# A change to a kernel

A Trainium2 kernel in Tile. Each change is traced through the code before it is run; then its result is given, and at the end why.

## The inputs

From the reference program:

~~~python
D_MODEL = 1024
BATCH = 1
SEQ = 2048
DEPTH = 1
CHUNK = 64
MEM_LEN = 256
FOX_HEADS = 8
FOX_HEAD_DIM = 64
FOX_WIDTH = FOX_HEADS * FOX_HEAD_DIM
POOL_WIDTH = D_MODEL - FOX_WIDTH
POOL_WINDOWS = (2, 4, 8, 16)
POOL_GROUPS = len(POOL_WINDOWS)
POOL_GROUP_DIM = POOL_WIDTH // POOL_GROUPS
IN_COLS = 3 * FOX_WIDTH + POOL_WIDTH + FOX_HEADS
MEM_HEADS = 4
MEM_HEAD_DIM = 128
MEM_WIDTH = MEM_HEADS * MEM_HEAD_DIM
D_FF = ((-(-8 * D_MODEL // 3) + 255) // 256) * 256
Q_BLOCK = 128
EPS = 1e-6
kernel_name = "fox_pool_hybrid_encoder"
_drawn_inputs = setup_inputs
def setup_inputs(seed: int = 0) -> dict:
    key = jax.random.key(seed)
    ks = jax.random.split(key, 24)
    f32 = jnp.float32
    D = D_MODEL
    def nrm(k, shape, fan_in):
        return jax.random.normal(k, shape, f32) * (fan_in ** -0.5)
    def gain(k, shape):
        return 1.0 + 0.05 * jax.random.normal(k, shape, f32)
    return {
        "x": jax.random.normal(ks[0], (BATCH, SEQ, D), f32),
        "mem": jax.random.normal(ks[1], (BATCH, MEM_LEN, D), f32),
        "g_mix": gain(ks[2], (DEPTH, D)),
        "w_in": nrm(ks[3], (DEPTH, D, IN_COLS), D),
        "b_forget": 3.0 + 0.5 * jax.random.normal(ks[4], (DEPTH, FOX_HEADS), f32),
        "g_q_fox": gain(ks[5], (DEPTH, FOX_HEAD_DIM)),
        "g_k_fox": gain(ks[6], (DEPTH, FOX_HEAD_DIM)),
        "w_pool": nrm(ks[7], (DEPTH, POOL_GROUPS, POOL_GROUP_DIM, POOL_GROUP_DIM), POOL_GROUP_DIM),
        "pool_scale": gain(ks[8], (DEPTH, POOL_WIDTH)),
        "w_out": nrm(ks[9], (DEPTH, D, D), D),
        "g_mem_q": gain(ks[10], (DEPTH, D)),
        "g_mem_kv": gain(ks[11], (DEPTH, D)),
        "w_mem_q": nrm(ks[12], (DEPTH, D, MEM_WIDTH), D),
        "w_mem_kv": nrm(ks[13], (DEPTH, D, 2 * MEM_WIDTH), D),
        "g_q_mem": gain(ks[14], (DEPTH, MEM_HEAD_DIM)),
        "g_k_mem": gain(ks[15], (DEPTH, MEM_HEAD_DIM)),
        "w_mem_out": nrm(ks[16], (DEPTH, MEM_WIDTH, D), MEM_WIDTH),
        "g_ffn": gain(ks[17], (DEPTH, D)),
        "w_gate_up": nrm(ks[18], (DEPTH, D, 2 * D_FF), D),
        "w_down": nrm(ks[19], (DEPTH, D_FF, D), D_FF),
    }
def setup_inputs(seed=0):
    import zlib
    import numpy as np
    out = dict(_drawn_inputs(seed))
    spreads = {}
    factors = {'g_q_fox': 6.075,
     'g_k_fox': 5.966,
     'g_mem_q': 8.0,
     'g_mem_kv': 8.0,
     'g_q_mem': 8.0,
     'g_k_mem': 8.0,
     'g_ffn': 8.0}
    for name, (base, spread) in spreads.items():
        noise = np.random.default_rng([zlib.crc32(name.encode()), seed]).standard_normal(out[name].shape)
        drawn = base * np.exp(spread * noise) if base else spread * noise
        out[name] = __import__('jax').numpy.asarray(drawn.astype(out[name].dtype))
    for name, factor in factors.items():
        out[name] = (out[name] * factor).astype(out[name].dtype)
    return out
~~~

## The kernel

This version passes the check below. Parts that the changes do not touch are left out, as marked.

~~~python
from contextlib import ExitStack
import concourse.bass as bass
import concourse.tile as tile
from concourse import mybir
from concourse.masks import make_identity
from concourse._compat import with_exitstack
F32 = mybir.dt.float32
F32R = mybir.dt.float32r
AF = mybir.ActivationFunctionType
ALU = mybir.AluOpType
AX = mybir.AxisListType
PSUM = bass.MemoryType.PSUM
DRAM = bass.MemoryType.DRAM
P = 128
S = 2048
D = 1024
KD = D // P
NT = S // P
H = 8
DH = 64
FOXW = H * DH
POOLW = D - FOXW
NG = 4
MEM = 256
MH = 4
MW = MH * P
FF = 2816
NF = FF // P
EPS = 1e-6
BIG = 3.0e38
QKVF = 3 * FOXW + H
ZB = QKVF // 4
@with_exitstack
def block_kernel(ctx: ExitStack, tc: tile.TileContext, x, xT, memT, cols, rows, w_qkvf, w_p, w_pool, w_out,
                 w_mem_q, w_mem_kv, w_mem_out, w_gu, w_down, g_ffn_row, out):
    nc = tc.nc
    EN = mybir.EngineType
    in_order = lambda *more: tc.manual_schedule(engines={EN.PE, *more})
    act, dve, pool, pe, sp = nc.scalar, nc.vector, nc.gpsimd, nc.tensor, nc.sync
    def opened(stack, name, bufs=1, **kw):
# ... lines 41 to 46 stand in the diff
        (sh, sl), (mh, ml) = st, mv
        pe.matmul(ps, lhsT=sh, rhs=mh, start=first, stop=False, skip_group_check=goes_on)
        pe.matmul(ps, lhsT=sh, rhs=ml, start=False, stop=False, skip_group_check=goes_on)
        pe.matmul(ps, lhsT=sl, rhs=mh, start=False, stop=last, skip_group_check=goes_on)
    def rsqrt(outp, ms, inv_n=None):
        if inv_n is not None:
            pool.tensor_scalar(out=ms, in0=ms, scalar1=inv_n, scalar2=EPS, op0=ALU.mult, op1=ALU.add)
        else:
            pool.tensor_scalar(out=ms, in0=ms, scalar1=EPS, scalar2=None, op0=ALU.add)
        n = ms.shape[-1]
        pool.tensor_tensor(out=outp, in0=ms, in1=mhalf[:, :n], op=ALU.pow)
    cst = opened(ctx, "cst")
    dr = opened(ctx, "dr", space=DRAM)
    colt = cst.tile([P, 32], F32, name="colt")
    sp.dma_start(colt[:], cols)
    rowt = cst.tile([P, 200], F32, name="rowt")
    g_mix, g_mem_q, g_mem_kv = (colt[:, 8 * i:8 * i + 8] for i in range(3))
    pscale, gq_mem, gk_mem = colt[:, 24:28], colt[:, 28:29], colt[:, 29:30]
    gqf, gkf, bfor = rowt[:, 0:64], rowt[:, 64:128], rowt[:, 128:136]
    pinv = rowt[:, 136:200].rearrange("p (g t) -> p g t", g=NG)
    ident = cst.tile([P, P], F32, name="ident")
    make_identity(nc, ident[:])
    ones = cst.tile([P, P], F32, name="ones")
    pool.memset(ones[:], 1.0)
    gffn = cst.tile([P, KD], F32, name="gffn")
    mhalf = cst.tile([P, 16], F32, name="mhalf")
    pool.memset(mhalf[:], -0.5)
    gqs = cst.tile([P, 2, DH], F32, name="gqs")
    identr = cst.tile([P, P], F32R, name="identr")
    gqm = cst.tile([P, 1], F32, name="gqm")
    def more_constants():
        dve.tensor_copy(identr[:], ident[:])
        dve.tensor_scalar(out=gqs[:, 0, :], in0=gqf, scalar1=-(DH ** -0.5), scalar2=None, op0=ALU.mult)
        dve.tensor_copy(gqs[:, 1, :], gkf)
        dve.tensor_scalar(out=gqm[:], in0=gq_mem, scalar1=P ** -0.5, scalar2=None, op0=ALU.mult)
    rstd = cst.tile([P, NT], F32, name="rstd")
    fl = cst.tile([P, H, NT], F32, name="fl")
    qkT = [dr.tile([4, P, S], F32, name=f"qkT{n}") for n in range(2 * H // 4)]
    vd = dr.tile([H, P, NT, P], F32, name="vd")
    cd = dr.tile([P, P], F32, name="cd")
    ld = [dr.tile([P, 4], F32, name=f"ld{n}") for n in range(4 * H)]
    mkvd = dr.tile([4, P, 1024], F32, name="mkvd")
    catT = [dr.tile([FOXW, 512], F32, name=f"catT{n}") for n in range(4)]
    h1d = [dr.tile([P, D], F32, name=f"h1d{n}") for n in range(NT)]
    h2d = [dr.tile([P, D], F32, name=f"h2d{n}") for n in range(NT)]
    xTk = xT.rearrange("(k p) t -> p k t", p=P)
    B = 256
    hps = ExitStack()
    hpa = opened(hps, "hpa")
    def slab(n, pl=None, dt=F32):
        n = ("qs", "kh", "kl", "cb")[n]
        return (pl or hpa).tile([P, S], dt, tag=n, name=n, bufs=1)
    xstack, lstack = ExitStack(), ExitStack()
    zp = opened(lstack, "zp")
    xp = opened(xstack, "xp", side="right")
    class Slots:
        def __init__(self, pl, shape, name, n):
            self.pl, self.shape, self.name = pl, shape, name
            self.free = list(range(n))
        def take(self, dt):
            n = self.free.pop(0)
            return n, self.pl.tile(self.shape, dt, tag=f"{self.name}{n}", name=f"{self.name}{n}", bufs=1)
    xsl = Slots(xp, [P, 2, B], "xl", 9)
    xlow = []
    def x_load(b, src=xTk, qs=range(4)):
        while len(xlow) > 4:
            xsl.free.append(xlow.pop(0))
        tiles = []
        for q in qs:
            n, raw = xsl.take(F32)
            sp.dma_start(raw[:], src[:, 2 * q:2 * q + 2, b * B:(b + 1) * B])
            tiles.append((n, raw))
        return tiles
    def x_split(tiles, part=None, qs=range(4)):
        for q in qs:
# ... lines 122 to 124 left out
            if part is not None:
                sq = xp.tile([P, 2, B], F32, tag="xsq", name="xsq", bufs=2)[:] if q else part
                act.activation(sq, raw[:], AF.Square, scale=1.0 / 32.0)
                if q:
                    pool.tensor_tensor(out=part, in0=part, in1=sq, op=ALU.add)
            m, lo = xsl.take(F32R)
            sub_hi(lo[:], raw[:], hi[:])
            xsl.free.append(n)
            xlow.append(m)
            tiles[q] = hi, lo
    def x_part(tiles, k):
        return tuple(t_[:, k % 2] for t_ in tiles[k // 2])
    def x_parts(tiles):
        return tuple(zip(*(x_part(tiles, k) for k in range(KD))))
    def split_gain(hi, lo, raw, gain):
        act.activation(hi, raw, AF.Copy, scale=gain)
        dve.scalar_tensor_tensor(out=lo, in0=raw, scalar=gain, in1=f(hi), op0=ALU.mult, op1=ALU.subtract)
    def split(hi, lo, raw, gain=None, eng=None):
        if gain is None:
            act.copy(hi, raw)
            sub_hi(lo, raw, hi, eng)
        else:
            split_gain(hi, lo, raw, gain)
# ... lines 148 to 152 left out
    with ExitStack() as c0:
# ... lines 154 to 177 left out
        def load_kv(k):
            wk[k] = w_in_hi(k, F32)[:, :2 * MW]
            sp.dma_start(wk[k], w_mem_kv[k * P:(k + 1) * P, :])
        def split_kv(k):
            t_ = slab(k % 3, dt=F32R)
            hi, lo = t_[:, :2 * MW], t_[:, 2 * MW:]
            w_ = MW if k == 0 else 2 * MW
            for c in range(0, 2 * MW, w_):
                split(hi[:, c:c + w_], lo[:, c:c + w_], wk[k][:, c:c + w_], g_mem_kv[:, k:k + 1])
            return hi, lo
        def load_w_in(k):
            n, raw = wsl.take(F32) if k < KD - 1 else (None, slab(3))
            w_raw[k] = n, raw[:, :QKVF]
            sp.dma_start(w_raw[k][1], w_qkvf[k * P:(k + 1) * P, :])
        def split_w_in(k):
# ... lines 193 to 195 left out
            split(whi[k][:], wlo[k][:], raw, g_mix[:, k:k + 1])
            wsl.free.append(n)
# ... lines 198 to 209 left out
        for k in range(KD):
# ... lines 211 to 213 left out
            elif k < 4:
                x_split(mt, mpart[:], (k,))
            wh, wl = split_kv(k)
            if k == 0:
                act.activation(mpart[:], raw[:], AF.Square, scale=1.0 / 32.0)
# ... lines 219 to 221 left out
            for m in range(2):
                ms_ = slice(m * P, (m + 1) * P)
                for a in range(2):
                    as_ = slice(a * MW, (a + 1) * MW)
# ... lines 226 to 228 left out
            if k == 1:
                sp.dma_start(rowt[:], rows.partition_broadcast(P))
# ... lines 231 to 242 left out
        sp.dma_start(gffn[:], g_ffn_row.rearrange("(k p) -> p k", p=P))
        mks_ = [slab(n, dt=F32R)[:].rearrange("p (a c) -> p a c", a=2) for n in (2, 0)]
        mkv = [t_[:, a] for t_ in mks_ for a in range(2)]
        mkh, mkl = (t_.rearrange("p (h m) -> p h m", h=MH) for t_ in mkv[:2])
        mvh, mvl = (t_.rearrange("p (m c) -> p m c", m=2) for t_ in mkv[2:])
        mks, msk = ([zp.tile([P, MH, P], F32, tag="st", name="mks", bufs=4) for _ in range(2)] for _ in range(2))
        for m in range(2):
            act.activation(mks[m][:].rearrange("p h d -> p (h d)"), kv[m][0][:], AF.Copy, scale=mr[:, m:m + 1])
            split_gain(mvh[:, m], mvl[:, m], kv[m][1][:], mr[:, m:m + 1])
        for n in range(2, 4):
            sp.dma_start(mkvd[n], f(mkv[n]))
# ... lines 254 to 263 left out
        def mem_keys():
            for m in range(2):
                tp = tpp.tile([P, MH, P], F32, tag="tp", name="tp", bufs=3)
                for h in range(MH):
                    pe.transpose(tp[:, h], mks[m][:, h], ident[:])
                ms_ = slice(m * P, (m + 1) * P)
                split_gain(mkh[:, :, ms_], mkl[:, :, ms_], tp[:], gk_mem)
            for n in range(2):
                sp.dma_start(mkvd[n], f(mkv[n]))
        with ExitStack() as c1:
            zpp = opened(xstack, "zpp", space=PSUM)
            def project(i, j, hs, ls, ns, k_outer=False):
                zps = {n: zpp.tile([P, ZB], F32, tag="z", name="zps", bufs=4) for n in ns}
                ts = slice(j * P, (j + 1) * P)
                for k, n in ([(k, n) for k in range(KD) for n in ns] if k_outer else [(k, n) for n in ns for k in range(KD)]):
                    sl = slice(n * ZB, (n + 1) * ZB)
                    mm3(zps[n][:], (hs[k][:, ts], ls[k][:, ts]), (whi[k][:, sl], wlo[k][:, sl]), k == 0, k == KD - 1)
                return zps
            def scaled(i, zps):
                z = slab(i % 2)
                for n in zps:
                    act.activation(z[:, n * ZB:(n + 1) * ZB], zps[n][:], AF.Copy, scale=rstd[:, i:i + 1])
# ... lines 286 to 292 left out
            def normed_heads(i, z):
                vq = slab(3)
                vr = vq[:, :1024].bitcast(F32R).rearrange("p (h a d) -> p h a d", h=H, a=2)
                zv = z[:, 1024:1536].rearrange("p (h d) -> p h d", h=H)
                act.copy(vr[:, :, 0, :], zv)
                sub_hi(vr[:, :, 1, :], zv, vr[:, :, 0, :])
                sp.dma_start(vd[:, :, i, :].rearrange("h p c -> p h c"), vq[:, :1024].rearrange("p (h c) -> p h c", h=H))
# ... lines 300 to 302 left out
                act.activation(qn, z[:, :1024], AF.Square, scale=0.125)
                ms = zp.tile([P, 2 * H], F32, tag="zms", name="zms", bufs=2)
                dve.tensor_reduce(out=ms[:], in_=qf, axis=AX.X, op=ALU.add)
                rq = zp.tile([P, 2 * H], F32, tag="zrq", name="zrq", bufs=2)
                rsqrt(rq[:], ms[:])
                return z, qn, rq
            def gained_heads(z, qn, rq):
                qf = qn.rearrange("p (h d) -> p h d", d=DH)
                qa = qn.rearrange("p (a h d) -> p a h d", a=2, h=H)
                dve.tensor_tensor(out=qf, in0=z[:, :1024].rearrange("p (h d) -> p h d", d=DH),
                                  in1=rq[:].unsqueeze(2).to_broadcast([P, 2 * H, DH]), op=ALU.mult)
                dve.tensor_tensor(out=qa, in0=qa, in1=gqs[:].unsqueeze(2).to_broadcast([P, 2, H, DH]),
                                   op=ALU.mult)
            def head_parts(z, qn, rq):
                qf = qn.rearrange("p (h d) -> p h d", d=DH)
                zr = slab(2, dt=F32R)[:].rearrange("p (h a d) -> p h a d", h=2 * H, a=2)
# ... lines 319 to 324 left out
            def to_heads(i, zr, qs):
                for q in qs:
                    st = zp.tile([P, 4, P], F32, tag="st", name="st", bufs=4)
                    tp = tpp.tile([P, 4, P], F32, tag="tp", name="tp", bufs=3)
                    for e in range(4):
                        pe.transpose(tp[:, e, :].bitcast(F32R),
                                     zr[:, 4 * q + e].rearrange("p a d -> p (a d)"), identr[:])
                    act.copy(st[:], tp[:])
                    sp.dma_start(qkT[q][:, :, i * P:(i + 1) * P].rearrange("h p t -> p h t"), st[:])
# ... lines 334 to 343 left out
            def load_w_p(k):
# ... lines 345 to 350 left out
                sp.dma_start(w_raw[k], w_p[k * P:(k + 1) * P, :])
            def split_w_p(k):
                split(wph[k][:], wpl[k][:], w_raw[k], g_mix[:, k:k + 1])
            def stat_diag(b):
                diag = xp.tile([P, 2, B], F32, tag="xsq", name="diag", bufs=2)[:, 0].rearrange("p (j t) -> p j t", j=2)
                for j in range(2):
                    dve.tensor_scalar(out=diag[:, j], in0=ident[:], scalar1=rstd[:, 2 * b + j:2 * b + j + 1],
# ... lines 358 to 378 left out
            def cumulated():
                HN = H * NT
# ... lines 381 to 387 left out
                act.activation(e[:], e[:], AF.Exp)
                act.activation(e[:], e[:], AF.Ln, bias=ones[:, 0:1], scale=1.0)
                dve.tensor_tensor(out=e[:], in0=mn[:], in1=e[:], op=ALU.subtract)
                yield
                tots = pt.tile([P, H, NT], F32, name="tots")
                car = pt.tile([P, H, NT], F32, name="car")
# ... lines 394 to 405 left out
                pe.transpose(ctp[:], e[:], ident[:])
                dve.tensor_copy(mn[:], ctp[:])
                sp.dma_start(cd[:], mn[:])
# ... lines 409 to 412 left out
            for b in range(NB):
                hs, ls = x_parts(xt)
                for j in range(2):
# ... lines 416 to 418 left out
                    elif b < NPRE:
                        put_w_p(wp, b)
                        load_w_p(b)
                    elif b == NB - 1:
# ... lines 423 to 450 left out
                    elif b < NPRE:
# ... lines 452 to 468 left out
            sp.dma_start(raw_pool[:], w_pool.rearrange("g c d -> c g d"))
            x_split(xt, qs=range(2))
            wop_raw = []
            for g in range(NG):
                wop_raw.append(pt.tile([P, D], F32, tag="xr", name="wr", bufs=4))
                sp.dma_start(wop_raw[g][:], w_out[FOXW + g * P:FOXW + (g + 1) * P, :])
# ... lines 475 to 479 left out
    cdr = cd[:].rearrange("(h i) t -> h (i t)", h=H)
    def load_values(h):
        v = hp.tile([P, NT, P], F32R, tag="v", name="v", bufs=2)
        sp.dma_start(f(v[:]), vd[h])
        return v
    def load_head(h, pl, queue=sp):
        qs, kh, kl = (slab(n, pl, F32R) for n in range(3))
        cb = slab(3, pl)
# ... lines 488 to 491 left out
        queue.dma_start(cb[:], cdr[h].partition_broadcast(P))
        return qs, kh, kl, cb
    with xstack:
        def split_part(pl, raw, name):
            hi = pl.tile([P, 512], F32R, name=name + "h")
            lo = pl.tile([P, 512], F32R, name=name + "l")
            split(hi[:], lo[:], raw)
            return hi, lo
        wpool = split_part(wp2, raw_pool[:].rearrange("p a c -> p (a c)"), "wpool")
        wph2, wpl2 = (t_[:].rearrange("p (g d) -> p g d", g=NG) for t_ in wpool)
# ... lines 502 to 537 left out
        def out_pool(b, poh, pol):
            for j in range(2):
                i = 2 * b + j
                ts = slice(j * P, (j + 1) * P)
                if b < NB - 1:
                    xr = pt.tile([P, D], F32, tag="xr", name="xr", bufs=4)[:]
                    sp.dma_start(xr, x[i * P:(i + 1) * P, :])
                else:
                    xr = x_last[:, j]
                for a in range(2):
                    ps = tpp.tile([P, 512], F32, tag="tp", name="oo", bufs=3)
                    for g in range(NG):
                        mm3(ps[:], (poh[:, g, ts], pol[:, g, ts]), (wop[g, a][0][:], wop[g, a][1][:]),
                            g == 0, g == NG - 1)
                    as_ = slice(a * 512, (a + 1) * 512)
                    dve.tensor_tensor(out=xr[:, as_], in0=ps[:], in1=xr[:, as_], op=ALU.add)
                (pool if b < NB - 1 else sp).dma_start(h1d[i][:], xr)
        with in_order():
            mixed, mxs, pos, wop = {}, {}, {}, {}
            for n in range(NB + 3):
# ... lines 558 to 563 left out
                    if n + 1 < NB:
                        rbp = stat_bcast(diag)
                    project_p(hs, ls, zs, range(KD), range(2, 4))
                    if n + 1 < NB:
                        xt = x_load(n + 1)
                        x_split(xt)
                    pT = columns(n, zs, rb, pT)
                    if n + 1 < NB:
                        rb = stat_rows(rbp)
                    if n <= 3:
                        next(cum)
                if n + 1 < NB:
                    nxt = x_parts(xt)
                if n == 5:
                    head0 = load_head(0, hpa)
                if n == NB:
                    lstack.close()
                    hp = opened(hps, "hp")
                    x_last = hp.tile([P, 2, D], F32, tag="v", name="xr", bufs=2)
                    sp.dma_start(x_last[:], x[(NT - 2) * P:, :].rearrange("(j p) c -> p j c", p=P))
                    v0 = load_values(0)
                if n - 3 >= 0:
                    out_pool(n - 3, *pos.pop(n - 3))
                if 0 <= n - 2 < NB:
                    pos[n - 2] = pooled(*mxs.pop(n - 2))
                if 0 <= n - 1 < NB:
                    mxs[n - 1] = mixed_parts(mixed.pop(n - 1))
                if n == 0:
                    rb = stat_rows(stat_bcast(stat_diag(1)))
                if n + 2 < NB:
                    diag = stat_diag(n + 2)
                if n < NB:
                    mixed[n] = windows(n, pT)
                if n == 1:
                    for a in range(2):
                        for g in range(NG):
                            wop[g, a] = split_part(wq_, wop_raw[g][:, a * 512:(a + 1) * 512], f"wop{g}{a}")
    LEAD, LAG = 22, 3
    EX, X2, INV = 7, 2, 2
    BACK, SCALE = 22, 12
    SHARE = 8
    rest, last_parts = [], []
    hpb = opened(hps, "hpb")
    wof, wq, cats = {}, {}, {}
    def load_cat(i):
        c = (wdp.tile([P, NT, P], F32R, tag="wd", name="v", bufs=1) if i == 1 else
             hp.tile([P, NT, P], F32R, tag="v", name="v", bufs=2))
        cats[i] = c[:, :NG], c[:, NG:2 * NG], f(c[:, 2 * NG:3 * NG])
        sp.dma_start(cats[i][2], catT[i // 4][:, i % 4 * P:(i % 4 + 1) * P].rearrange("(k p) t -> p k t", p=P))
    def split_cat(i):
        hi, lo, raw = cats[i]
        dve.tensor_copy(hi, raw)
        sub_hi(lo, raw, hi)
    with ExitStack() as c0:
        spool = opened(c0, "spool")
        tpool = opened(c0, "tpool")
        sps = opened(c0, "sps", space=PSUM)
        tps = opened(c0, "tps", space=PSUM)
        aps = opened(c0, "aps", space=PSUM)
        due = []
        def later(n, fn):
            due.append([n, fn])
        def tick():
            for e_ in due:
                e_[0] -= 1
# ... lines 629 to 645 stand in the diff
                                   compare_op=ALU.is_ge, fill=BIG, base=q * P, channel_multiplier=1)
                mx = tpool.tile([P, 5], F32, tag="mx", name="mx", bufs=8)
                for c in range(b + 1):
                    w = min(512, n - 512 * c)
                    wn = max(256, w)
                    cs = slice(512 * c, 512 * c + w)
                    ps = sps.tile([P, 512], F32, tag="s", name="sps", bufs=3)
# ... lines 653 to 659 stand in the diff
                        if b:
# ... lines 661 to 669 stand in the diff
                    yield True
            later(EX + X2 + INV, lambda: inverse(unit))
        def inverse(unit):
            h, b = unit["u"]
            l = unit["l"]
            li = tpool.tile([P, 4], F32, tag="li", name="li", bufs=8)
            pool.tensor_tensor(out=li[:], in0=l[:, :, 0], in1=l[:, :, 1], op=ALU.add)
            dve.reciprocal(li[:], li[:])
            sp.dma_start(ld[4 * h + b], li[:])
            later(BACK, lambda: inverse_back(unit))
        def inverse_back(unit):
            h, b = unit["u"]
            unit["lb"] = lbs = tpool.tile([DH, 512], F32, tag="lbs", name="lbs", bufs=3)
            sp.dma_start(lbs[:], ld[4 * h + b].rearrange("t q -> (t q)").partition_broadcast(DH))
        def finish(unit, acc):
            h, b = unit["u"]
            fo = tpool.tile([DH, 512], F32, tag="fo", name="fo", bufs=3)
            act.copy(fo[:], acc[DH:, :])
            dve.tensor_tensor(out=fo[:], in0=acc[:DH, :], in1=fo[:], op=ALU.add)
            later(SCALE, lambda: scale(unit, fo))
        def scale(unit, fo):
            h, b = unit["u"]
            pool.tensor_tensor(out=fo[:].rearrange("p (q t) -> p q t", q=4), in0=fo[:].rearrange("p (q t) -> p q t", q=4),
                               in1=unit["lb"][:].rearrange("p (t q) -> p q t", q=4), op=ALU.mult)
            pool.dma_start(catT[b][h * DH:(h + 1) * DH, :], fo[:])
        nchunk = [0]
        def value_items(unit):
            h, b = unit["u"]
            v = unit["head"][4]
            nk = 4 * (b + 1)
            acc = aps.tile([P, 512], F32, tag="acc", name="acc", bufs=2)
            wait = []
            state = dict(n=0)
            def weighted(j, qa, ph, pl):
                for pm in (ph, pl):
                    state["n"] += 1
                    pe.matmul(acc[:, qa * P:], lhsT=v[:, j, :], rhs=pm[:, qa * P:], start=state["n"] == 1,
                              stop=state["n"] == 2 * nk)
            def step(flush=False):
                for e_ in list(wait):
                    e_[0] -= 1
                    if e_[0] < 0 or flush:
# ... lines 712 to 722 stand in the diff
                    for t_ in (ph, pl):
                        pool.memset(f(t_[:, qa * P:q0 * P]), 0.0)
                sl = slice(q0 * P, 512)
                nchunk[0] += 1
                lag = LAG
                if nchunk[0] % SHARE == 0 and 0 < j < nk - 4 and not (h == H - 1 and b >= 2):
                    lag += 2
                    pf = tpool.tile([P, 512], F32, tag="pf", name="pf", bufs=2)
                    act.copy(pf[:], tp[:])
                    pool.tensor_tensor(out=ph[:], in0=pf[:], in1=ones[:, 0:1].to_broadcast([P, 512]), op=ALU.mult)
                    sub_hi(pl[:], pf[:], ph[:], pool)
                else:
                    act.copy(ph[:, sl], tp[:, sl])
                    sub_hi(pl[:, sl], tp[:, sl], ph[:, sl])
# ... lines 737 to 742 stand in the diff
            later(2, drain)
        heads = {0: (*head0, v0)}
        units = [dict(u=(h, b)) for h in range(H) for b in range(NT // 4)]
        def halves(pl):
            t_ = [slab(n, pl, F32R) for n in range(4)]
            return [(t_[n // 4][:, n % 4 * 512:(n % 4 + 1) * 512], t_[2 + n // 4][:, n % 4 * 512:(n % 4 + 1) * 512])
                        for n in range(8)]
        def load_w_of():
            parts = halves(hpa)
            for n, (hi, lo) in enumerate(parts):
# ... lines 753 to 768 stand in the diff
                    if c < 3:
                        v = raw[:, n % 2 * 512:(n % 2 + 1) * 512]
                    else:
                        t_ = hp.tile([P, 512], F32, tag="cm", name="wqc", bufs=3)
                        sp.dma_start(t_[:], w_mem_q[n * P:(n + 1) * P, :])
                        v = t_[:]
                    job = lambda hi=hi, lo=lo, n=n, v=v: split(hi, lo, v, g_mem_q[:, n:n + 1])
                    if n < 4:
                        later(6 + 4 * n, job)
                    else:
                        (rest if c < 3 else last_parts).append(job)
        def all_scores():
            for un in units:
                h, b = un["u"]
                if b == 1 and h + 1 < H:
# ... lines 784 to 791 stand in the diff
            later(4, lambda: split_cat(0))
            load_w_q()
        def all_values():
            for un in units:
                yield from value_items(un)
        with in_order(EN.DVE, EN.Activation):
            sg, vg = all_scores(), all_values()
            lead, more = 0, True
            while True:
                if more and lead < LEAD:
                    n = next(sg, None)
                    more = n is not None
                    lead += more
                else:
                    n = next(vg, None)
                    if n is None:
                        break
                    lead -= 1
                tick()
            while due:
                tick()
            for job in rest:
                job()
    def turn(bank, src, n, hi, lo, gain=None):
        for q in range(0, n, 4):
            tp = bank()
            for e_ in range(4):
                pe.transpose(tp[:, e_], src[:, q + e_], ident[:])
            if gain is None:
                act.copy(hi(q), tp[:])
                sub_hi(lo(q), tp[:], hi(q))
            else:
                act.activation(hi(q), tp[:], AF.Copy, scale=gain)
                dve.scalar_tensor_tensor(out=lo(q), in0=tp[:], scalar=gain, in1=f(hi(q)), op0=ALU.mult,
                                         op1=ALU.subtract)
    FT = 512
    hTd = [dr.tile([KD, P, FT], F32, name=f"hTd{n}") for n in range(S // FT)]
    actd = [[dr.tile([P, FT], F32, name=f"act{t}b{n}") for n in range(S // FT)] for t in range(NF)]
    SLABS = ("x11", "x12", "s2", "s1")
    NK = NF // 2
    wsum = [{f"t{n}": dr.tile([P, FT], F32, name=f"wt{n}k{k}") for n in range(1, 5)} for k in range(NK)]
    act_sum = [[{f"s{n}": dr.tile([P, FT], F32, name=f"as{n}k{k}p{p_}") for n in range(1, 5)} for k in range(NK)]
               for p_ in range(2)]
    late_d = {op: [dr.tile([P, FT], F32, name=f"{op}d{j}") for j in range(4)] for op in ("s3", "s4")}
    ops = {}
    def slab_op(op):
        n = SLABS.index(op)
        hi, lo = (slab(2 * (n % 2) + c, (hpa, hpb)[n // 2], F32R) for c in range(2))
        ops[op] = [(hi[:, j * FT:(j + 1) * FT], lo[:, j * FT:(j + 1) * FT]) for j in range(4)]
    def token_ops(ps_, j, raw, names, eng=dve):
        x11, x12, x21, x22 = raw
        for n, x_ in enumerate(raw):
            sp.dma_start(x_, hTd[2 * ps_ + n // 2][j + 4 * (n % 2)])
        tt = lambda o, p_, q_, op, e_=dve: e_.tensor_tensor(out=o, in0=p_, in1=q_, op=op)
        def put(nm, v):
            if nm in names:
                split(*ops[nm][j], v)
            elif nm in late_d:
                pool.dma_start(late_d[nm][j][:], v)
        put("x11", x11)
        put("x12", x12)
        put("x22", x22)
        tt(x22, x21, x22, ALU.add)
        tt(x21, x11, x21, ALU.subtract, eng)
        yield
        tt(x11, x22, x11, ALU.subtract)
        put("s2", x11)
        put("s1", x22)
        put("s3", x21)
        tt(x12, x12, x11, ALU.subtract, eng)
# ... lines 862 to 864 left out
    def turn_normed(i, q, hn, tp, st):
        for e_ in range(4):
            pe.transpose(tp[:, e_], hn[:, e_ * P:(e_ + 1) * P], ident[:])
        dve.tensor_tensor(out=st[:], in0=tp[:], in1=gffn[:, q:q + 4].unsqueeze(2).to_broadcast([P, 4, P]), op=ALU.mult)
# ... lines 869 to 873 left out
    def word_pair():
        if not places:
            places.extend(range(8))
        t_ = pair_place(places.pop(0))
        return t_[:, 0], t_[:, 1]
    def weights_raw(t, pl, tag):
        raw = pl.tile([P, KD, 2, P], F32, tag=tag, name="graw", bufs=2 if tag == "v" else 1)
        sp.dma_start(raw[:], w_gu[t].rearrange("p (k a c) -> p k a c", k=KD, a=2))
        return raw
    def weight_ops(raw):
        b = {(kh, a): raw[:, 4 * kh:4 * kh + 4, a] for kh in range(2) for a in range(2)}
        quad = lambda v: v.rearrange("p (k c) -> p k c", k=4)
        sum_ = lambda n: quad(hp.tile([P, FT], F32, tag="cm", name=n, bufs=3)[:])
        w = {}
        def put(nm, v):
            w[nm] = hi, lo = word_pair()
            split(quad(hi), quad(lo), v)
# ... lines 891 to 910 left out
    with ExitStack() as c0:
# ... lines 912 to 916 left out
        def h1t(i):
            h1 = h1p.tile([P, D], F32, tag="h1", name="h1", bufs=6)
            sp.dma_start(h1[:], h1d[i][:])
# ... lines 920 to 927 left out
        def out_fox(i, a):
            h1, (hi, lo, _) = h1s[i], cats[i]
            ps = bigp.tile([P, 512], F32, tag="mm", name="mmps", bufs=2)
            for g in range(NG):
                mm3(ps[:], (hi[:, g], lo[:, g]), wof[g, a], g == 0, g == NG - 1)
            as_ = slice(a * 512, (a + 1) * 512)
            dve.tensor_tensor(out=h1[:, as_], in0=ps[:], in1=h1[:, as_], op=ALU.add)
        def transposed(src, n, hi, lo, gain=None, tag="tp"):
            turn(lambda: bigp.tile([P, 4, P], F32, tag=tag, name="tp2", bufs=2), src, n, hi, lo, gain)
        def query(h1):
            junk = ptp.tile([P, D], F32, tag="pm", name="junk", bufs=2)
            ms = tk.tile([P, 1], F32, tag="hms", name="hms", bufs=2)
            act.activation(junk[:], h1[:], AF.Square, scale=1.0 / 32.0, accum_out=ms[:])
# ... lines 941 to 947 left out
        def query_norm(r, hTh, hTl):
            ps = bigp.tile([P, 512], F32, tag="mm", name="mmps", bufs=2)
            for k in range(KD):
                mm3(ps[:], (hTh[:, k], hTl[:, k]), wq[k], k == 0, k == KD - 1)
            mq = hp.tile([P, MH, P], F32, tag="cm", name="mq", bufs=3)
            act.activation(mq[:].rearrange("p h d -> p (h d)"), ps[:], AF.Copy, scale=r[:])
            sq = hp.tile([P, MH, P], F32, tag="cm", name="mqsq", bufs=3)
# ... lines 955 to 966 left out
        def softmax(mqh, mql, late):
# ... lines 968 to 970 left out
            ng = tk.tile([P, MH], F32, tag="ng4", name="ng4", bufs=2)
            dve.tensor_reduce(out=ng[:], in_=sc[:], axis=AX.X, op=ALU.max, negate=True)
            pm = ptp.tile([P, MH, MEM], F32, tag="pm", name="pm", bufs=2)
            l4 = tk.tile([P, MH], F32, tag="l4", name="l4", bufs=2)
            for h in range(MH):
                act.activation(pm[:, h], sc[:, h], AF.Exp, bias=ng[:, h:h + 1], scale=1.0, accum_out=l4[:, h:h + 1])
# ... lines 977 to 980 left out
        def weights_tm(pm, pTh, pTl, j):
            ts = slice(j * P, (j + 1) * P)
            transposed(pm[:].rearrange("p h (m t) -> p (h m) t", m=2), 2 * MH,
                       lambda q: pTh[:].rearrange("p h m t -> p (h m) t")[:, q:q + 4, ts],
                       lambda q: pTl[:].rearrange("p h m t -> p (h m) t")[:, q:q + 4, ts], tag="mo" if j else "tp")
        def mem_values(pTh, pTl):
            moh, mol = (pair_place(n)[:].rearrange("p a (h t) -> p (a h) t", t=B) for n in (5, 6))
            for h2 in range(2):
                mo = bigp.tile([P, 2, B], F32, tag="mo", name="mops", bufs=2)
                for e_ in range(2):
                    h = 2 * h2 + e_
                    hs_ = slice(h * P, (h + 1) * P)
# ... lines 993 to 997 left out
        def mem_out(i, h1, mo, a):
            ts = slice((i % 2) * P, (i % 2 + 1) * P)
            as_ = slice(a * 512, (a + 1) * 512)
            ps = bigp.tile([P, 512], F32, tag="mm", name="mmps", bufs=2)
            for k in range(MH):
                mm3(ps[:], (mo[0][:, k, ts], mo[1][:, k, ts]), (wm[k, a][0][:], wm[k, a][1][:]),
                    k == 0, k == MH - 1)
            dve.tensor_tensor(out=h1[:, as_], in0=ps[:], in1=h1[:, as_], op=ALU.add)
            if a == 1:
# ... lines 1007 to 1011 left out
                act.activation(hn[:], h1[:], AF.Square, scale=1.0 / 32.0, accum_out=ms[:])
                r = tk.tile([P, 1], F32, tag="fr", name="fr", bufs=2)
                rsqrt(r[:], ms[:])
                act.activation(hn[:], h1[:], AF.Copy, scale=r[:])
                hns[i] = hn
        hns = {}
        def ffn_turn(i):
            hn = hns.pop(i)
            own = h1p.tile([P, KD, P], F32, tag="h1", name="hst", bufs=6) if i == NT - 5 else None
            for q in range(0, KD, 4):
                turn_normed(i, q, hn[:, q * P:(q + 4) * P], bigp.tile([P, 4, P], F32, tag="tp", name="tp2", bufs=2),
                            own[:, q:q + 4] if own is not None else hp.tile([P, 4, P], F32, tag="cm", name="hst", bufs=3))
# ... lines 1024 to 1028 left out
        with in_order(EN.SP):
# ... lines 1030 to 1040 left out
            mkh, mkl = (t_.rearrange("p (h m) -> p h m", h=MH) for t_ in mkv[:2])
            mvh, mvl = (t_.rearrange("p (m c) -> p m c", m=2) for t_ in mkv[2:])
            wm = {}
            for n in range(NT + 1):
# ... lines 1045 to 1055 left out
                if n < 2:
                    for e_ in range(2 * n, 2 * n + 2):
                        sp.dma_start(f(mkv[e_]), mkvd[e_])
                elif n < 4:
                    for h in range(2 * n - 4, 2 * n - 2):
                        for a in range(2):
                            wm[h, a] = hi, lo = [w4.tile([P, 512], F32R, name=f"wm{h}{a}{c}") for c in "hl"]
                            raw = hp.tile([P, 512], F32, tag="cm", name="wmr", bufs=3)
                            sp.dma_start(raw[:], w_mem_out[h * P:(h + 1) * P, a * 512:(a + 1) * 512])
                            split(hi[:], lo[:], raw[:])
# ... lines 1066 to 1088 left out
                elif i < NT:
# ... lines 1090 to 1094 left out
                elif i < NT:
# ... lines 1096 to 1113 left out
    with hps, ExitStack() as c0:
        fb = opened(c0, "ffb")
        fps = opened(c0, "fps", space=PSUM)
        last_pair.append(fb)
        temp = lambda n: fb.tile([P, FT], F32, tag="t", name=n, bufs=14)[:]
        bank = lambda n: fps.tile([P, FT], F32, tag=f"bk{n}", name=f"bk{n}", bufs=1)[:]
        OPS = ("x11", "x12", "s2", "s1", "s3", "s4", "x22")
# ... lines 1121 to 1124 left out
        def load_late(op):
            late_raw[op] = [temp("xr") for _ in range(4)]
            for j in range(4):
                sp.dma_start(late_raw[op][j], hTd[1][j + 4] if op == "x22" else late_d[op][j][:])
        def put_late(op):
            for j in range(4):
                split(*ops[op][j], late_raw[op][j])
        late_raw = {}
        def late_tile(i):
            halves = [temp("h2") for _ in range(2)]
            ms = fb.tile([P, 2], F32, tag="fms", name="fms", bufs=2)
            for a, hv in enumerate(halves):
                sp.dma_start(hv, h2d[i][:, a * FT:(a + 1) * FT])
                act.activation(bank(6 + a), hv, AF.Square, scale=1.0 / 32.0, accum_out=ms[:, a:a + 1])
# ... lines 1139 to 1141 left out
            for hv in halves:
                act.activation(hv, hv, AF.Copy, scale=r[:])
# ... lines 1144 to 1159 left out
        def load_down(k):
            down_raw[k] = raw = wdp.tile([P, 4, FT], F32, tag="wd", name="wdr", bufs=1)
            for c in range(2):
                sp.dma_start(raw[:, 2 * c:2 * c + 2],
                             w_down[:, (2 * k + c) * P:(2 * k + c + 1) * P, :].rearrange("a p c -> p a c"))
        def act_sums(ps_, k, blocks, names):
            to = lambda nm: act_sum[ps_][k][nm]
            for nm in names:
                p_, q_, op = dict(s3=("a11", "a21", ALU.subtract), s1=("a21", "a22", ALU.add),
                                  s2=("s1", "a11", ALU.subtract), s4=("a12", "s2", ALU.subtract))[nm]
# ... lines 1170 to 1172 left out
        def product(ps, wop, xop, first):
            for j in range(4):
                cs = slice(j * P, (j + 1) * P)
                mm3(ps, (wop[0][:, cs], wop[1][:, cs]), ops_now[xop][j], first and j == 0, j == 3, not first)
        def gate_up(ps_, between, follow, head, turned=0):
            prev = None
            blocks = {}
            for t in range(NF + 1):
                cur = None
                if t < NF:
# ... lines 1183 to 1187 left out
                    a, b, c = (bank(3 * ((t + turned) % 2) + n) for n in range(3))
                    cur = dict(t=t, w=w, a=a, b=b)
                    product(a, w["b11"], "x11", True)
                    s1 = temp("s1")
                    act.copy(s1, a)
# ... lines 1193 to 1196 left out
                if prev:
# ... lines 1198 to 1204 left out
                    if odd:
                        act_sums(ps_, k, blocks, ("s1", "s2"))
                if cur:
                    product(c, w["b21"], "x12", True)
                    dve.tensor_tensor(out=s1, in0=c, in1=s1, op=ALU.add)
                    act.activation(s1, s1, AF.Silu)
                    cur["s1"] = s1
                else:
                    next(follow)
                if prev:
                    product(prev["b"], prev["w"]["b22"], "s4", False)
                    dve.tensor_tensor(out=prev["s2"], in0=prev["b"], in1=prev["s2"], op=ALU.add)
                    dve.tensor_tensor(out=prev["s2"], in0=prev["s2"], in1=prev["s1"], op=ALU.mult)
# ... lines 1218 to 1220 left out
                if cur:
# ... lines 1222 to 1226 left out
                    product(b, w["t1"], "s1", True)
# ... lines 1228 to 1232 left out
        def down(ps_, between):
# ... lines 1234 to 1238 left out
            products = ((ad(0, 0), wd(0, 0), X, True, "11"), (ad(0, 1), wd(0, 1), Y, True, "11"),
                        (as_("s2"), ws("t2"), X, False, "12"), (as_("s1"), ws("t1"), Y, True, "22"),
# ... lines 1241 to 1244 left out
            for n, (xs, wsrc, banks, begins, to) in enumerate(products):
                ps = [bank(m) for m in banks] if begins else held[banks]
                if begins:
                    held = {**(held if n else {}), banks: ps}
                last = n == len(products) - 1
                place = lambda j: (slice((4 * (2 * ps_ + int(to[0]) - 1) + j) * P, (4 * (2 * ps_ + int(to[0]) - 1) + j + 1) * P),
                                   slice((int(to[1]) - 1) * FT, int(to[1]) * FT))
                def part(j, k, x, w):
                    mm3(ps[j], (x[0][:, j * P:(j + 1) * P], x[1][:, j * P:(j + 1) * P]), w,
                        begins and k == 0, k == NK - 1, not begins)
                def residual(j):
                    o = temp("o")
                    rows_, cs = place(j)
                    sp.dma_start(o, h2d[rows_.start // P][:, cs])
                    return o
                def take(j, fresh):
                    o = outs[to][j]
                    dve.tensor_tensor(out=o, in0=ps[j], in1=o, op=ALU.add)
                    if not fresh or to == "21":
                        rows_, cs = place(j)
                        pool.dma_start(out[rows_, cs], o)
                fresh = to not in outs
                kept = {}
                for k in range(NK):
# ... lines 1269 to 1274 left out
                    sp.dma_start(raw[:, m], xs(k))
                    sp.dma_start(raw[:, m + 1], wsrc(k))
                    split(*x, raw[:, m])
                    split(*w, raw[:, m + 1])
# ... lines 1279 to 1294 left out
        with in_order(EN.SP):
# ... lines 1296 to 1300 left out
            for n in range(LATE):
                early[4 + 2 * n, 1] = [lambda n=n: turns.update({n: late_tile(NT - LATE + n)})]
                for a in range(2):
                    early.setdefault((5 + 2 * n + a, 1 - a), []).append(lambda n=n, a=a: turns[n](a))
            for k in range(NK):
                early.setdefault((2 * k, 1), []).append(lambda k=k: load_down(k))
                early.setdefault((2 * k + 1, 1), []).append(lambda k=k: down_sums(k))
# ... lines 1308 to 1321 left out
def _laid_out(inp):
# ... lines 1323 to 1334 left out
    rows = [a["g_q_fox"][0], a["g_k_fox"][0], a["b_forget"][0], pinv.reshape(-1)]
    arr = {
        "x": a["x"][0], "xT": a["x"][0].T, "memT": a["mem"][0].T,
        "cols": np.concatenate(cols, axis=1), "rows": np.concatenate(rows),
        "w_qkvf": np.concatenate([w_in[:, :3 * FOXW], w_in[:, 3 * FOXW + POOLW:]], axis=1),
        "w_p": w_in[:, 3 * FOXW:3 * FOXW + POOLW],
        "w_pool": a["w_pool"][0], "w_out": a["w_out"][0], "w_mem_q": a["w_mem_q"][0],
# ... lines 1342 to 1347 left out
def kernel(**inputs):
# ... lines 1349 to 1352 left out
    for name, a in _laid_out(inputs).items():
        arrays[f"in_{name}_dram"] = a
        args.append(nc.dram_tensor(f"in_{name}_dram", a.shape, mybir.dt.from_np(a.dtype), kind="ExternalInput").ap())
    args.append(nc.dram_tensor("out_0_dram", (S, D), F32, kind="ExternalOutput").ap())
# ... lines 1357 to 1360 left out
~~~

## The check

Each version is built for the chip and then run in the instruction-level simulator with its race detector on. The run must end, and the outputs must be finite and agree with the reference within bounds. A version can fail by a data race, a semaphore race, a deadlock, NaN or inf, wrong values, a read of memory that it has not written, or a refusal by the build. The simulator fills memory that was never written with NaN and refuses most reads of bytes that still belong to an earlier tile. Tile gives a tile its slot at its first write; tiles of one tag take their slots in the order in which the code first writes them, while other ready work may be reordered; a deadlock over slots is found when the kernel is built.

## Change 1, to the kernel above

~~~diff
--- before.py
+++ after.py
@@ -41,6 +41,11 @@
         return stack.enter_context(tc.tile_pool(name=name, bufs=bufs, reuse_waits="tile", **kw))
     def f(ap):
         return ap.bitcast(F32)
+    def turned(out, src):
+        return pe.transpose(out.bitcast(F32R), src, identr[:])
+    def needs(inst, *others):
+        for o in others:
+            tc.add_manual_dep(inst.ins, o.ins.name, mybir.DependencyInfo(mybir.DependencyClass.Sync, mybir.DependencyReason.DATA))
     def sub_hi(lo, src, hi, eng=None):
         (eng or dve).tensor_tensor(out=lo, in0=src, in1=f(hi), op=ALU.subtract)
     def mm3(ps, st, mv, first, last, goes_on=False):
@@ -629,17 +634,23 @@
             for e_ in [e_ for e_ in due if e_[0] <= 0]:
                 due.remove(e_)
                 e_[1]()
+        def row_tile(b, q, g, dt):
+            n = f"s{b}q{q}g{g}"
+            w_ = min(1024, 512 * (b + 1) - 1024 * g)
+            t_ = spool.tile([P, w_ + 2], dt, tag=n, name=n, bufs=1)
+            if dt == F32R:
+                pool.memset(f(t_[:, w_:]), 0.0)
+            return t_[:, :w_]
         def score_items(unit):
             h, b = unit["u"]
             qs, kh, kl, cb, v = unit["head"]
             unit["l"] = l = tpool.tile([P, 4, 2], F32, tag="l", name="l", bufs=4)
             pool.memset(l[:], 0.0)
-            unit["rows"] = []
+            unit["exps"] = [[], []]
             for q in range(4):
                 i = 4 * b + q
                 n = (i + 1) * P
-                s = spool.tile([P, 512 * (b + 1)], F32, tag=f"s{b}", name=f"s{b}", bufs=4)
-                unit["rows"].append(s)
+                s = [row_tile(b, q, g, F32) for g in range(b // 2 + 1)]
                 cm = hp.tile([P, 512], F32, tag="cm", name="cm", bufs=3)
                 w_ = (q + 1) * P
                 pool.affine_select(out=cm[:, :w_], in_=cb[:, 512 * b:512 * b + w_], pattern=[[-1, w_]],
@@ -653,7 +664,7 @@
                     for a, kk in enumerate((kh, kl)):
                         pe.matmul(ps[:, :wn], lhsT=qs[:, i * P:(i + 1) * P], rhs=kk[:, 512 * c:512 * c + wn],
                                   start=(a == 0), stop=(a == 1))
-                    dve.tensor_tensor_reduce(out=s[:, cs], in0=ps[:, :w], in1=(cm[:, :w] if c == b else cb[:, cs]),
+                    dve.tensor_tensor_reduce(out=s[c // 2][:, 512 * (c % 2):512 * (c % 2) + w], in0=ps[:, :w], in1=(cm[:, :w] if c == b else cb[:, cs]),
                                              scale=1.0, scalar=BIG, op0=ALU.add, op1=ALU.min, accum_out=mx[:, c:c + 1])
                     if c == b:
                         ng = mx[:, 4:5] if b else mx[:, 0:1]
@@ -661,9 +672,9 @@
                             later(3, lambda mx=mx, ng=ng: dve.tensor_reduce(out=ng, in_=mx[:, :b + 1], axis=AX.X,
                                                                              op=ALU.min))
                         def expo(s=s, l=l, q=q, ng=ng, n=n, g=0):
-                            w2 = min(1024, n - 1024 * g)
-                            sl = slice(1024 * g, 1024 * g + w2)
-                            act.activation(s[:, sl], s[:, sl], AF.Exp, bias=ng, scale=-1.0, accum_out=l[:, q, g:g + 1])
+                            v_ = s[g][:, :min(1024, n - 1024 * g)]
+                            unit["exps"][g].append(act.activation(v_, v_, AF.Exp, bias=ng, scale=-1.0,
+                                                                  accum_out=l[:, q, g:g + 1]))
                         later(EX, expo)
                         if n > 1024:
                             later(EX + X2, lambda expo=expo: expo(g=1))
@@ -712,11 +723,17 @@
                         wait.remove(e_)
                         weighted(*e_[1])
             for j in range(nk):
+                if j % 8 == 0:
+                    exps = unit["exps"][j // 8]
+                    assert len(exps) == 4
+                    rows = [row_tile(b, q, j // 8, F32R) for q in range(4)]
                 q0 = max(0, j - 4 * b)
                 qa = min(q0, 2)
                 tp = tps.tile([P, 512], F32, tag="tp", name="tp", bufs=3)
                 for q in range(q0, 4):
-                    pe.transpose(tp[:, q * P:(q + 1) * P], unit["rows"][q][:, j * P:(j + 1) * P], ident[:])
+                    t_ = turned(tp[:, q * P:(q + 1) * P], rows[q][:, j % 8 * P:(j % 8 + 1) * P])
+                    if j % 8 == 0:
+                        needs(t_, exps[q])
                 ph = tpool.tile([P, 512], F32R, tag="ph", name="ph", bufs=5)
                 pl = tpool.tile([P, 512], F32R, tag="pl", name="pl", bufs=5)
                 if qa < q0:
@@ -737,6 +754,8 @@
                 wait.append([lag, (j, qa, ph, pl)])
                 step()
                 yield True
+            if (h, b) == (H - 1, 0):
+                load_w_of()
             def drain():
                 step(True)
                 finish(unit, acc)
@@ -753,16 +772,16 @@
                 wof[n // 2, n % 2] = hi, lo
                 def load(n=n, hi=hi, lo=lo):
                     g, a = n // 2, n % 2
-                    raw = spool.tile([P, 512], F32, tag="s0", name="wofr", bufs=4)
-                    sp.dma_start(raw[:], w_out[g * P:(g + 1) * P, a * 512:(a + 1) * 512])
-                    later(14, lambda: split(hi, lo, raw[:], eng=pool))
-                later(14 + 4 * n, load)
+                    raw = row_tile(0, n % 4, 0, F32)
+                    sp.dma_start(raw, w_out[g * P:(g + 1) * P, a * 512:(a + 1) * 512])
+                    later(13, lambda: split(hi, lo, raw, eng=pool))
+                later(1 + 4 * n, load)
         def load_w_q():
             parts = halves(hpb)
             for c in range(4):
                 if c < 3:
-                    raw = spool.tile([P, 1024], F32, tag="s1", name="wqr", bufs=4)
-                    sp.dma_start(raw[:].rearrange("p (k c) -> p k c", k=2),
+                    raw = row_tile(1, c, 0, F32)
+                    sp.dma_start(raw.rearrange("p (k c) -> p k c", k=2),
                                  w_mem_q[c * 2 * P:(c + 1) * 2 * P, :].rearrange("(k p) c -> p k c", p=P))
                 for n in range(2 * c, 2 * c + 2):
                     wq[n] = hi, lo = parts[n]
@@ -784,8 +803,6 @@
                     heads[h + 1] = load_head(h + 1, (hpa, hpb)[(h + 1) % 2])
                 if b == 3 and h + 1 < H:
                     heads[h + 1] += (load_values(h + 1),)
-                elif h + 1 == H and b == 2:
-                    load_w_of()
                 un["head"] = heads[h]
                 yield from score_items(un)
             load_cat(0)
~~~

### Trace

1. Hunks in order.
 - Helpers `turned` (PE transpose, output bitcast to F32R, `identr`) and `needs` (manual Sync edges) are added.
 - `row_tile(b, q, g, dt)` is added: tags `s{b}q{q}g{g}` in `spool`, `bufs=1`, width `w_ + 2`. For F32R it memsets the two end columns. It replaces tags `s0`..`s3` with four buffers.
 - `score_items`: `s` becomes a list over g, and `unit["exps"]` replaces `unit["rows"]`.
 - The DVE reduction writes `s[c // 2]` at column `512 * (c % 2)`.
 - `expo` works in place on `s[g]` and records the instruction.
 - `value_items` allocates `rows` in F32R at j = 0 and 8, and transposes from these with `needs`.
 - `load_w_of` is called after the value items of (7, 0). Its staging tags become `s0q{n%4}g0`, with delays 13 and 1+4n. `load_w_q` stages in `s1q{c}g0`.

2. Space. Before: 4·(512+1024+1536+2048)·4 = 81920 bytes per partition. After: the widths per q are 512, 1024, 1024+512 and 1024+1024, the same sum, plus 8 bytes for each of 24 tags. That is 192 bytes, or 768 if each tag rounds up to 32. The growth is small.

3. Score indices. For b=3, c=0..3 goes to `s[0]` columns 0 and 512, then `s[1]` columns 0 and 512. For b=2, c=2 goes to `s[1]` column 0, width `min(1024, 1536-1024)` = 512. For i=8, n=1152, so `w` at c=2 is 128 and expo g=1 covers 128 columns. Value j=8 for b=2 has q0=0 and reads columns 0..127 of each row. At j=11 only q=3 is read, at columns 384..511, and n=1536 there. No read goes past the exp-written span.

4. Is `exps` complete when asserted? Each unit has 4(b+1) items on both sides, 40 per head. In the first trips 22 score items run before value item 0. Scores of (0,0) are items 0..3, and exp follows 7 ticks later, before value item 0. In a middle trip, b=3 scores are items 24..39 of the head and its values begin 22 items behind, with two ticks per pair, so 7 or 9 ticks fit. At the end, score item 319 leaves lead at 22 with value 298 next. Its own tick takes 7 to 6, value 298 to 5, the exhausted `next(sg)` to 4, and values 299..302 to 0. Exp g=0 is therefore recorded before value 304, the first of (7,3). Exp g=1 comes two ticks later, well before item 312. `assert len(exps) == 4` holds.

5. Can one slot per tag deadlock? For b=3, head h scores at 24..39, values match score positions 46..61, and the next head scores the same tag from 64. For b=0: 0..3, then 22..25, then 40. For b=2: 12..23, 34..45, then 52. For b=1: 4..11, 26..33, then 44. Each tag is first written in the order F32, F32R, F32 of the next head, with the previous readers earlier in the in-order PE, DVE and ACT streams. No cycle appears.

6. Staging for `w_out`. The call comes on resuming after value item 283, where the F32R tiles of (7,0) have all their transposes issued. Load n is at tick 1+4n, the split at 14+4n, and the next load on that tag at 17+4n. The use precedes the reallocation. `halves(hpa)` takes slabs whose head 6 has been scored; head 7 lives in `hpb`. `load_w_q` runs at the score end near value 298, past the (7,1) values 284..291, so `s1q{c}g0` has its F32R tile behind it. `while due: tick()` flushes what remains.

7. Is the PE operand legal? The source, `identr` and the bitcast output are all F32R, as in `to_heads`. `identr` is written in `more_constants`. The Trainium skill's PSUM page says a transpose writes the input dtype uncast, so no rounding in the transpose follows from it. `pool.memset(f(t_[:, w_:]), 0.0)` is an SBUF write on GpSimd, which is legal. The parameter `turned=0` of `gate_up` shadows only there.

8. Who writes the bytes that the transposes read, under that name? Score writes go through the tile of `s = [row_tile(b, q, g, F32) ...]`: first the DVE reduction, then exp in place. The read is `rows[q][:, j % 8 * P:(j % 8 + 1) * P]`, where `rows = [row_tile(b, q, j // 8, F32R) for q in range(4)]`. That call makes a new tile of the same tag with a fresh name binding. It does not return the old tile.

9. What does the new tile get written? Only `t_[:, w_:]`, two columns. For (b, q, g) = (0, 0, 0), w_ = 512: columns 512 and 513 are zeroed and 0..511 receive no write under the F32R tile. The first transpose reads columns 0..127 of it. With `bufs=1` the address is the F32 tile's, so the intended exponentials are physically there, and they are not NaN.

10. Is the order secured? `needs(t_, exps[q])` ties each j%8==0 transpose to its exp, with all four q taken since q0=0 at j=0 and at j=8 of b=2 and 3. Later j follow on in-order PE. The next F32 tile waits for release by these transposes. No race or stale-value fault shows in timing.

11. Does order suffice for the stated check? The check refuses most reads of bytes that still belong to an earlier tile. The two-column memset takes the slot but overwrites only its own columns. Columns 0..127 were last written by the F32 tile, which must be released for the F32R tile to hold the only slot. The manual edge orders instructions and does not make those bytes the new tile's. Every unit does this, starting at value item 0 of (0,0).

12. Weighing. The indices, tick counts, slot order and space close, and values would be right if the bytes were accepted. The one access with no writer under its own tile is `turned(tp[...], rows[q][...])`, certain on every schedule and met at the first value item. By the stated rule this is a read of another tile's data. Some doubt remains about whether ownership is tracked below the granularity of the whole slot. The forecast is a refused read at the first F32R row transpose.

Verdict before the run: it reads memory that it has not written, or goes out of bounds (chance of passing: 36 in 100).

### Result

The version passed the check. It also gave the right result on a Trainium2 chip.

## Why change 1 passed

A near version failed with a data race:

~~~text
RaceCondition: Single-core race (core 0)
READ(s0q0g0_11495) without proper synchronization with prior op WRITE(s0q0g0_11447) that updates DMAHW0_49 to 640, but this READ only waited on DMAHW0_49 >= 624. The prior op is SDMA packets on HWDGE queue of SP (qSPDynamicHW) engines 0,1,2,3,4,5,6,7,8,9,10,11,12,13,14,15 (#312 on engine 0).
Prior Instruction I-11448 :  SP DMACopy wait:S[Activation_49]>=829 out=[dt.float32@s0q0g0_11447_set:[[514, 128], [1, 512]]] in=[dt.float32@in_w_out_dram_set:[[1024, 128], [1, 512]]] queue=qSPDynamicHW mode=Copy oob_is_err=True cce_op=AluOpType.bypass single_packet=False ant_dge_precooked=True  update:S[DMAHW0_49]+=16
[cut]
~~~

From that version to this one (the hunks that bear on the fault; 4 others are left out):

~~~diff
--- before.py
+++ after.py
@@ -728,5 +732,7 @@
                 tp = tps.tile([P, 512], F32, tag="tp", name="tp", bufs=3)
                 for q in range(q0, 4):
-                    turned(tp[:, q * P:(q + 1) * P], rows[q][:, j % 8 * P:(j % 8 + 1) * P])
+                    t_ = turned(tp[:, q * P:(q + 1) * P], rows[q][:, j % 8 * P:(j % 8 + 1) * P])
+                    if j % 8 == 0:
+                        needs(t_, exps[q])
                 ph = tpool.tile([P, 512], F32R, tag="ph", name="ph", bufs=5)
                 pl = tpool.tile([P, 512], F32R, tag="pl", name="pl", bufs=5)
@@ -749,4 +755,6 @@
                 step()
                 yield True
+            if (h, b) == (H - 1, 0):
+                load_w_of()
             def drain():
                 step(True)
@@ -767,6 +775,6 @@
                     raw = row_tile(0, n % 4, 0, F32)
                     sp.dma_start(raw, w_out[g * P:(g + 1) * P, a * 512:(a + 1) * 512])
-                    later(14, lambda: split(hi, lo, raw, eng=pool))
-                later(14 + 4 * n, load)
+                    later(13, lambda: split(hi, lo, raw, eng=pool))
+                later(1 + 4 * n, load)
         def load_w_q():
             parts = halves(hpb)
@@ -796,6 +804,4 @@
                 if b == 3 and h + 1 < H:
                     heads[h + 1] += (load_values(h + 1),)
-                elif h + 1 == H and b == 2:
-                    load_w_of()
                 un["head"] = heads[h]
                 yield from score_items(un)
~~~

The riskiest access is `turned(tp[...], rows[q][...])`. It reads exponentials that were written under an older F32 tile of the same tag. The `pool.memset` of the two end columns makes the F32R tile the owner of the only slot and leaves the other bytes intact. `needs(t_, exps[q])` orders the first transpose of each row after its exp. PE order carries that to the later j, because the Trainium skill's TensorE page says matmuls start and complete in program order.

This holds only if the row's F32 tile is the last writer of those columns. In the near version `load_w_of()` ran at score item 292, with loads at `14 + 4 * n`. Load 0 then falls in the tick after value item 277, before (7,0) takes its rows at item 280. The tag order became scores, `w_out`, F32R. The message shows that pair: the write to `s0q0g0_11447` comes from `in_w_out_dram`, and the read is under `s0q0g0_11495`, likely a transpose, since the reading instruction is cut off. The read waited for 624, not 640.

Calling `load_w_of()` after the last item of (7,0) puts load 0 in the tick after item 284. Whether the move passes without `needs` was not run.

The trace in hindsight. Step 11 led to the wrong forecast. The manual edge indeed "does not make those bytes the new tile's", and the memset "overwrites only its own columns"; but the check refuses only most reads of an earlier tile's bytes, and this one, by a PE transpose, was accepted. The step granted that the memset "takes the slot" and left columns 0..127 to the F32 tile, but did not ask whether this read is one that the check lets through. The stated rule is "Tile gives a tile its slot at its first write": the slot moves as a whole, so after the memset the old exponentials lie in the new tile's slot. They had been written, so they are not NaN, as step 9 itself found. The passing run confirms that this read is accepted. The pad columns in `row_tile`, written only for F32R, exist for this takeover of the slot.

Step 12 carries the expected refusal into its forecast; step 8 only records that the call makes a new tile, which is true. Step 6 reached the line that matters, the call after item 283, and its tick counts hold. It treated the place as a staging reuse question only. It did not note that an earlier load would put weights under the rows of (7,0).

To carry over. When a new tile of a `bufs=1` tag deliberately inherits bytes from the previous tile, ask whether its first write takes the slot, and whether the check refuses the read of those bytes: it refuses most such reads, though it accepted this one by a PE transpose. Then check that no other user of the tag is written between the two, and that an explicit edge orders the real writer before the read.
